# A change to a kernel

A Trainium2 kernel in raw Bass. Each change is traced through the code before it is run; then its result is given, and at the end why.

## The inputs

From the reference program:

~~~python
D_MODEL = 1024
BATCH = 1
SEQ = 512
DEPTH = 2
CHUNK = 64
LEFT_CHUNKS = 8
BAND = LEFT_CHUNKS + 1
N_HEADS = 16
HEAD_DIM = D_MODEL // N_HEADS
D_ATT = N_HEADS * HEAD_DIM
REL_CLIP = 128
N_REL = 2 * REL_CLIP + 1
D_RNN = ((4 * D_MODEL // 3 + 127) // 128) * 128
RNN_BLOCKS = 16
RNN_BLOCK_DIM = D_RNN // RNN_BLOCKS
CONV_WIDTH = 4
LRU_C = 8.0
D_FF = ((8 * D_MODEL // 3 + 127) // 128) * 128
EPS = 1e-6
IN_SPLITS = (D_RNN, 2 * D_RNN, 2 * D_RNN + D_ATT, 2 * D_RNN + 2 * D_ATT,
             2 * D_RNN + 3 * D_ATT, 2 * D_RNN + 3 * D_ATT + D_MODEL)
D_IN = 2 * D_RNN + 3 * D_ATT + 2 * D_MODEL
kernel_name = "hybrid_rglru_chunkattn_macaron"
_drawn_inputs = setup_inputs
def setup_inputs(seed: int = 0) -> dict:
    key = jax.random.key(seed)
    ks = jax.random.split(key, 32)
    nrm = lambda k, shape, scale: jax.random.normal(k, shape, jnp.float32) * scale
    gain = lambda k, shape: 1.0 + 0.02 * jax.random.normal(k, shape, jnp.float32)
    u = jax.random.uniform(ks[9], (DEPTH, D_RNN), jnp.float32, minval=0.9, maxval=0.999)
    a0 = u ** (1.0 / LRU_C)
    return {
        "x": nrm(ks[0], (BATCH, SEQ, D_MODEL), 1.0),
        "norm_ffn1": gain(ks[1], (DEPTH, D_MODEL)),
        "ffn1_w_gate": nrm(ks[2], (DEPTH, D_MODEL, D_FF), D_MODEL ** -0.5),
        "ffn1_w_up": nrm(ks[3], (DEPTH, D_MODEL, D_FF), D_MODEL ** -0.5),
        "ffn1_w_down": nrm(ks[4], (DEPTH, D_FF, D_MODEL), D_FF ** -0.5),
        "norm_mix": gain(ks[5], (DEPTH, D_MODEL)),
        "w_in": nrm(ks[6], (DEPTH, D_MODEL, D_IN), D_MODEL ** -0.5),
        "gate_bias": nrm(ks[7], (DEPTH, 2 * D_MODEL), 0.01),
        "conv_w": nrm(ks[8], (DEPTH, CONV_WIDTH, D_RNN), CONV_WIDTH ** -0.5),
        "conv_b": nrm(ks[10], (DEPTH, D_RNN), 0.01),
        "rg_w_a": nrm(ks[11], (DEPTH, RNN_BLOCKS, RNN_BLOCK_DIM, RNN_BLOCK_DIM), RNN_BLOCK_DIM ** -0.5),
        "rg_b_a": nrm(ks[12], (DEPTH, D_RNN), 0.01),
        "rg_w_x": nrm(ks[13], (DEPTH, RNN_BLOCKS, RNN_BLOCK_DIM, RNN_BLOCK_DIM), RNN_BLOCK_DIM ** -0.5),
        "rg_b_x": nrm(ks[14], (DEPTH, D_RNN), 0.01),
        "rg_lambda": jnp.log(a0) - jnp.log1p(-a0),
        "w_up_a": nrm(ks[15], (DEPTH, D_RNN, D_MODEL), D_RNN ** -0.5),
        "q_gain": gain(ks[16], (DEPTH, HEAD_DIM)),
        "k_gain": gain(ks[17], (DEPTH, HEAD_DIM)),
        "rel_table": nrm(ks[18], (DEPTH, N_HEADS, N_REL), 0.1),
        "w_up_b": nrm(ks[19], (DEPTH, D_ATT, D_MODEL), D_ATT ** -0.5),
        "w_out": nrm(ks[20], (DEPTH, D_MODEL, D_MODEL), D_MODEL ** -0.5),
        "norm_ffn2": gain(ks[21], (DEPTH, D_MODEL)),
        "ffn2_w_gate": nrm(ks[22], (DEPTH, D_MODEL, D_FF), D_MODEL ** -0.5),
        "ffn2_w_up": nrm(ks[23], (DEPTH, D_MODEL, D_FF), D_MODEL ** -0.5),
        "ffn2_w_down": nrm(ks[24], (DEPTH, D_FF, D_MODEL), D_FF ** -0.5),
    }
def setup_inputs(seed=0):
    import zlib
    import numpy as np
    out = dict(_drawn_inputs(seed))
    spreads = {}
    factors = {'norm_ffn1': 4.392,
     'norm_mix': 5.79,
     'gate_bias': 8.0,
     'rg_b_a': 23.293,
     'rg_b_x': 8.0,
     'q_gain': 8.0,
     'k_gain': 8.0,
     'rel_table': 7.362,
     'norm_ffn2': 4.984,
     'conv_b': 3.129}
    for name, (base, spread) in spreads.items():
        noise = np.random.default_rng([zlib.crc32(name.encode()), seed]).standard_normal(out[name].shape)
        drawn = base * np.exp(spread * noise) if base else spread * noise
        out[name] = __import__('jax').numpy.asarray(drawn.astype(out[name].dtype))
    for name, factor in factors.items():
        out[name] = (out[name] * factor).astype(out[name].dtype)
    return out
~~~

## The kernel

This version passes the check below. Parts that the changes do not touch are left out, as marked.

~~~python
from contextlib import ExitStack
import numpy as np
import concourse.bass as bass
from concourse import mybir
F32, F32R = mybir.dt.float32, mybir.dt.float32r
ACT, ALU = mybir.ActivationFunctionType, mybir.AluOpType
P = 128
D, S, DEPTH = 1024, 512, 2
HEADS, HD, CHUNK = 16, 64, 64
REL_CLIP, CONV, LRU_C, EPS = 128, 4, 8.0, 1e-6
RNN = ((4 * D // 3 + P - 1) // P) * P
RB = RNN // 16
FF = ((8 * D // 3 + P - 1) // P) * P
KD, KR, KF, KS = D // P, RNN // P, FF // P, S // P
PAIR = 2 * P
TURNS = FF // PAIR
SLOTS, AHEAD = 4, 3
HALF = S // 2
# ... lines 19 to 25 stand in the diff
IDLE_TURNS = (16, 4)
CW = 4 * PAIR
XR0, YR0, Q0 = 0, RNN, 2 * RNN
K0, V0, G0 = Q0 + D, Q0 + 2 * D, Q0 + 3 * D
NB = RNN // RB
REST, MAIN = P - RB, KR
GROUPS = [[0, 1], [2, 3], [4, 5, 11], [6, 7, 12, 13], [8, 14, 9, 15, 10]]
GATED = [b for group in GROUPS for b in group]
HELD = 4
ORDER = np.concatenate([np.r_[t * RB:(t + 1) * RB, MAIN * RB + t * REST:MAIN * RB + (t + 1) * REST] for t in range(KR)])
def pieces(b):
    first, last = (b - MAIN) * RB, (b - MAIN + 1) * RB
    return [(t, RB + max(first - t * REST, 0), RB + min(last - t * REST, REST), max(t * REST - first, 0))
            for t in range(first // REST, (last - 1) // REST + 1)]
def rest_of(t):
    return [b for b in range(MAIN, NB) if any(p[0] == t for p in pieces(b))]
def moved(l, b, step):
    turn = (b - MAIN) % step
    return 16 * (sum(len(pieces(n)) for n in range(MAIN + turn, b + 1, step))
                 + l * sum(len(pieces(n)) for n in range(MAIN + turn, NB, step)))
def gates_through(l, b):
    return l * 2 * NB + 2 * (GATED.index(b) + 1)
G8 = [(0, 4), (4, 8)]
G22 = [(0, 4), (4, 8), (8, 12), (12, 16), (16, 20), (20, 22)]
G11A = [(0, 4), (4, 8), (8, 11)]
# ... lines 51 to 57 stand in the diff
def ring_at(l, f):
    return l * CHUNKS + f * (FFN_CHUNKS + MIX_CHUNKS)
PAR, NPAR = {}, 0
for _name, _n in (("ffn1_next", KD), ("mix", KD), ("ffn2", KD), ("gate", 2 * KD), ("conv_w", CONV * KR),
                  ("conv_b", KR), ("b_a", NB), ("b_x", NB), ("lam", KR), ("q_gain", 1), ("k_gain", 1)):
    PAR[_name] = NPAR
    NPAR += _n
RELW = 2 * REL_CLIP + 1
RELPAD = 3 * P - 1
RELROW = 5 * P
SCRATCH = 2048
# ... lines 69 to 84 left out
    def step(self, sem, by=1):
        self.all[self.names[id(sem)]].n += by
# ... lines 87 to 89 left out
    def now(self, sem, back=0):
        self.step(sem, -back)
        v = self.all[self.names[id(sem)]].n
        self.step(sem, back)
        return v
    def next(self, sem, by=1):
        self.step(sem, by)
        return self.now(sem)
def trunk(nc, x_in, w_gate1, w_up1, w_down1, w_in, rg_band, w_up_a, w_up_b, w_out, w_gate2, w_up2, w_down2,
# ... lines 99 to 102 left out
    with ctx:
        def sb(name, shape, dt=F32):
            return ctx.enter_context(nc.sbuf_tensor(name, shape, dt))
        def views(*parts):
            made = []
            with ExitStack() as scope:
                for n, (name, shape, dt) in enumerate(parts):
                    made.append(scope.enter_context(nc.sbuf_tensor(name, shape, dt)))
            return made
# ... lines 112 to 125 left out
        h_hi, h_lo = views(("h_hi", [P, KD, S], F32R), ("h_lo", [P, KD, S], F32R))
        y_tok, = views(("y_tok", [P, KS, D], F32))
        sb("h_and_y_tok", [P, 2, KD, S])
        raw = sb("raw", [P, SLOTS, CW])
        whi, wlo = sb("whi", [P, SLOTS, CW], F32R), sb("wlo", [P, SLOTS, CW], F32R)
        tmp = sb("tmp", [P, 2, S])
        square = sb("square", [P, 2, S])
        rstd = square[:, 0, :]
        rstd_mix = sb("rstd_mix", [P, S])
        square_hi, square_lo = sb("square_hi", [P, 2, S], F32R), sb("square_lo", [P, 2, S], F32R)
        R = KR * S
        act_hi, act_lo, gate, _ = views(("act_hi", [P, KF, S], F32R), ("act_lo", [P, KF, S], F32R),
                                        ("gate", [P, 2, S], F32), ("pad_f", [P, 2048 - 8], F32))
# ... lines 139 to 147 stand in the diff
        u2, s1 = square[:, 1, :], rstd_mix[:, :]
        u, u_parts, _, rest_u = views(("u", [P, KR, S], F32), ("u_parts", [P, 2, KR, S], F32R),
                                      ("pad_r_gate", [P, R], F32), ("rest_u", [P, 2, 2, S], F32R))
        _, i_and_r = views(("pad_u", [P, 2 * R], F32), ("i_and_r", [P, 2, KR, S], F32))
        u_hi, u_lo = u_parts[:, 0, :, :], u_parts[:, 1, :, :]
        i_gate, r = i_and_r[:, 0, :, :], i_and_r[:, 1, :, :]
        block_u = [square_hi, square_lo, rest_u[:, 0, :, :], rest_u[:, 1, :, :]]
        block_gates = [tmp, square]
        _, scan, y = views(("pad_a", [P, R], F32), ("scan", [P, KR, S], F32), ("y", [P, KR, S], F32))
        ya_hi, _, ya_lo = views(("ya_hi", [P, KR, S], F32R), ("pad_b", [P, 2 * R], F32), ("ya_lo", [P, KR, S], F32R))
        TRI, N = P * (KS * (KS + 1) // 2), KD * S
        q, k, ya_out, gb_out, v, p0, p1, pt0, band2, pt1_tail = views(
# ... lines 160 to 162 left out
        o_hi, o_lo = views(("o_hi", [P, KD, S], F32R), ("o_lo", [P, KD, S], F32R))
        _, m_hi, m_lo = views(("pad_h", [P, 4 * N], F32), ("m_hi", [P, KD, S], F32R), ("m_lo", [P, KD, S], F32R))
        x_tok, _, rel_t = views(("x_tok", [P, KS, D], F32), ("pad_r", [P, 4 * N + KS * D + 3 * TRI - KS * D], F32),
# ... lines 166 to 172 left out
        hi_made, lo_made, chunk_begun = sem("hi_made"), sem("lo_made"), sem("chunk_begun")
        raw_loaded = [sem(f"raw_loaded{s}") for s in range(SLOTS)]
        for_act, for_dve = sem("for_act"), sem("for_dve")
        bank_read = [sem(f"bank_read{b}") for b in range(8)]
        silu_made = sem("silu_made")
# ... lines 178 to 197 left out
        counted = {
            "hi_made": hi_made, "lo_made": lo_made, "chunk_begun": chunk_begun, "for_act": for_act,
            "silu_made": silu_made, "for_dve": for_dve, "square_made": square_made, "square_used": square_used, "square_split": square_split, "norm_hi": norm_hi, "norm_split": norm_split,
# ... lines 201 to 214 left out
        product, sum_made, sum_lo = sem("product"), sem("sum_made"), sem("sum_lo")
        held_loaded = [sem(f"held_loaded{n}") for n in range(4)]
        gate_scaled = sem("gate_scaled")
        t_step, t_made, t_high, t_split = sem("t_step"), sem("t_made"), sem("t_high"), sem("t_split")
        counted.update({"product": product, "sum_made": sum_made, "sum_lo": sum_lo, "gate_scaled": gate_scaled,
# ... lines 220 to 232 left out
        STARTS = {"lo_made": SLOTS}
# ... lines 234 to 237 left out
        def laid(kind, *banks):
            return {(kind, t): b for t, b in enumerate(banks)}
# ... lines 240 to 247 left out
        def score_at(t, e, i):
            b = {3: 2 * e + 1, 2: 2 * e, 1: TURN_BANK[2][e] if t else 2 * e + 1, 0: 2 * e}[i]
            at = 3 * P if i == 0 and t else 0
            return b, slice(at, at + (i + 1) * P)
        block = ctx.enter_context(nc.Block())
        @block.sync
        def _(sp):
            C = counts()
            place = [0]
            lows = [SLOTS]
            low_of_slot = [0] * SLOTS
            def load(src, shape, held=P, low=None):
                s = place[0] % SLOTS
                place[0] += 1
                if low_of_slot[s]:
                    sp.wait_ge(lo_made, low_of_slot[s])
                if low is None:
                    lows[0] += 1
                    low = lows[0]
                low_of_slot[s] = low
                n = int(np.prod(shape))
                dst = raw[0:held, s, 0:n].rearrange("p (a b) -> p a b", a=shape[0])
                sp.dma_start(dst, src).then_inc(raw_loaded[s], 16)
            def rows(w, kt):
                return w.rearrange("l (k p) n -> p (l k) n", p=P)
            def pairs(w, kt, l, col, n_pairs, groups):
                v_ = rows(w, kt)
                for j in range(n_pairs):
                    for a, b in (groups[j] if isinstance(groups[0], list) else groups):
                        load(v_[:, bass.ds(l * kt + a, b - a), col + j * PAIR:col + (j + 1) * PAIR], (b - a, PAIR))
            def ffn(w_gate, w_up, w_down, l, f, behind_first=None):
                g_, u_ = rows(w_gate, KD), rows(w_up, KD)
                if behind_first:
                    for w, (a, b), parts in ((g_, G8[0], (0, 1)), (u_, G8[0], (2,)), (g_, G8[1], ()), (u_, G8[1], ())):
                        load(w[:, bass.ds(l * KD + a, b - a), 0:PAIR], (b - a, PAIR))
                        for part in parts:
                            behind_first(part)
                else:
                    for w in (g_, u_):
                        for a, b in G8:
                            load(w[:, bass.ds(l * KD + a, b - a), 0:PAIR], (b - a, PAIR))
                def held(n, dst, j, g):
                    a, b = G8[g]
                    sp.dma_start(dst.rearrange("p (a b) -> p a b", a=b - a),
                                 g_[:, bass.ds(l * KD + a, b - a), j * PAIR:(j + 1) * PAIR]
# ... lines 293 to 301 stand in the diff
                    held(2, w_a22[:, :], j + 1, 1)
# ... lines 303 to 311 stand in the diff
                sp.wait_ge(u_split, l * KR + pieces(b)[-1][0] + 1)
                if b - MAIN >= HELD:
                    sp.wait_ge(for_act, KD + gates_through(l, b - HELD))
                for t, first, last, to in pieces(b):
                    sp.dma_start(block_u[slot][to:to + last - first, :, :].bitcast(F32),
                                 u_parts[first:last, :, t, :].bitcast(F32)).then_inc(u_moved[slot], 16)
            def gates_move(l, b):
                sp.wait_ge(gate_made, gates_through(l, b))
                for t, first_row, last_row, to in pieces(b):
                    sp.dma_start(i_and_r[first_row:last_row, :, t, :],
                                 block_gates[(b - MAIN) % 2][to:to + last_row - first_row, :, :]
                                 ).then_inc(gates_moved[(b - MAIN) % 2], 16)
            def x_in_tiles(part):
                x_t = x_in.rearrange("b (t p) d -> p (b t) d", p=P)
                at = slice(X_PARTS[part][0] * P, X_PARTS[part][1] * P)
                for n in range(2):
                    toks = slice(n * KS // 2, (n + 1) * KS // 2)
                    sp.dma_start(x_tok[:, toks, at], x_t[:, toks, at]).then_inc(x_loaded[2 * part + n], 16)
            for l in range(DEPTH):
                final = l == DEPTH - 1
                if l:
                    sp.wait_ge(par_free, l)
                    sp.dma_start(par[:, :].rearrange("p (a n) -> p a n", a=1),
                                 params.rearrange("l p n -> p l n")[:, bass.ds(l, 1), :]).then_inc(par_loaded, 16)
# ... lines 336 to 338 left out
                def gate_weights(n):
                    first = 2 * RB * sum(len(group) for group in GROUPS[:n])
                    last = first + 2 * RB * len(GROUPS[n])
                    load(bands[:, bass.ds(l, 1), first:last], (1, last - first), RB)
                def half_pair(base, j, g):
                    a, b = G8[g]
                    load(win[:, bass.ds(l * KD + a, b - a), base + j * PAIR:base + (j + 1) * PAIR], (b - a, PAIR))
                def last_tile(base):
                    load(win[:, bass.ds(l * KD, KD), base + (KR - 1) * P:base + KR * P], (KD, P))
                pairs(w_in, KD, l, XR0, 3, G8)
                gate_weights(0)
                pairs(w_in, KD, l, XR0 + 3 * PAIR, 1, G8)
                gate_weights(1)
                pairs(w_in, KD, l, XR0 + 4 * PAIR, 1, G8)
# ... lines 353 to 375 left out
                pairs(w_in, KD, l, G0, KD // 2, G8)
                pairs(w_up_a, KR, l, 0, KD // 2, UP_A)
                pairs(w_in, KD, l, Q0, KD, G8)
                sp.wait_ge(band_masked, C.next(band_masked))
                sp.wait_ge(rel_stored, 32)
                def band_of(head):
                    n = head % BANDS_HELD
                    rows_ = rel_band[:, :, :].rearrange("h p n -> p h n")[:, bass.ds(l * HEADS + head, 1), :]
                    for p_, w_ in ((0, S - CHUNK), (CHUNK, S)):
                        sp.dma_start(bias_of[n][p_:p_ + CHUNK, 0:w_].rearrange("p (a n) -> p a n", a=1),
# ... lines 386 to 388 left out
                for half in range(2):
                    for a in range(0, KD, 2):
                        load(win[:, bass.ds(l * KD + a, 2), V0 + half * S:V0 + (half + 1) * S], (2, S))
                up_b = rows(w_up_b, KD)
                for t in range(KD + 1):
                    if t < KD:
                        load(win[:, bass.ds(l * KD, KD), G0 + (KD + t) * P:G0 + (KD + t + 1) * P], (KD, P))
                    else:
                        load(up_b[:, bass.ds(l * KD, 4), 0:PAIR], (4, PAIR))
                    if t >= 2:
                        sp.wait_ge(exp_made, C.next(exp_made, 2 * KS))
# ... lines 400 to 402 left out
                load(up_b[:, bass.ds(l * KD + 4, 4), 0:PAIR], (4, PAIR))
                for j in range(1, KD // 2):
                    for a, b in G8:
                        load(up_b[:, bass.ds(l * KD + a, b - a), j * PAIR:(j + 1) * PAIR], (b - a, PAIR))
                pairs(w_out, KD, l, 0, KD // 2, G8)
# ... lines 408 to 410 left out
            for c, (a, b) in enumerate(ENDS):
                for n in range(2):
                    sp.wait_ge(out_made[n], c + 1)
                    sp.dma_start(out_t[:, n * half:(n + 1) * half, a * P:b * P],
                                 y_tok[:, n * half:(n + 1) * half, a * P:b * P]).then_inc(out_stored, 16)
            sp.wait_ge(out_stored, 2 * len(ENDS) * 16)
        @block.gpsimd
        def _(pool):
            C = counts()
            nc.gpsimd.memset(soft[:, 0, :], 0.0).then_inc(lo_made, SLOTS)
            nc.gpsimd.memset(soft[:, 1, :], 0.0).then_inc(square_used, 2)
            nc.gpsimd.memset(ident[:, :], 0.0).then_inc(consts_made, 1)
            nc.gpsimd.memset(ones[:, :].bitcast(F32), 1.0).then_inc(chunk_begun, AHEAD)
            nc.gpsimd.memset(ones_head[:, :].bitcast(F32), 0.0).then_inc(consts_made, 1)
            pool.wait_ge(consts_made, 2)
            nc.gpsimd.affine_select(out=ident[:, :], in_=ident[:, :], compare_op=ALU.not_equal, fill=1.0, base=0,
# ... lines 427 to 432 left out
            def lo(src):
                s = ring[0] % SLOTS
                ring[0] += 1
                pool.wait_ge(hi_made, ring[0])
                nc.gpsimd.tensor_tensor(wlo[:, s, :], src, whi[:, s, :].bitcast(F32), ALU.subtract
                                        ).then_inc(lo_made, 1)
            def plain(n):
                for _ in range(n):
                    lo(raw[:, place[0] % SLOTS, :])
                    place[0] += 1
            def ffn():
# ... lines 444 to 455 stand in the diff
                plain(MIX_CHUNKS)
                ffn()
        @block.scalar
        def _(act):
            C = counts()
            place, at = [0], [0]
            def ring(n=1):
                for _ in range(n):
                    s = place[0] % SLOTS
                    place[0] += 1
                    act.wait_ge(raw_loaded[s], C.next(raw_loaded[s], 16))
                    rounded(raw[:, s, :])
# ... lines 468 to 472 left out
            def rounded_held(n, src):
                act.wait_ge(held_loaded[n], C.next(held_loaded[n], 16))
                rounded(src)
            def rounded_sum(base, n, src):
                act.wait_ge(sum_made, base + n)
                rounded(src)
# ... lines 479 to 507 left out
            def ffn(gains, ends=False, first=None, behind=None, ahead=2):
                sum_high()
                ring(ahead - 1)
                for j in (T3, T2, T1, T4):
                    act.wait_ge(t_made, C.next(t_made))
                    nc.scalar.activation(t_hi[:, j, :, :], tf[:, j, :, :], ACT.Copy).then_inc(t_high, C.made(t_high))
                rstd_from(4)
                if first:
                    first()
                for m in range(2):
                    C.step(bank_read[m])
                    act.wait_ge(bank_read[m], C.now(bank_read[m]))
                    nc.scalar.activation(gates4[:, m, :], gates4[:, m, :], ACT.Silu
                                         ).then_inc(silu_made, C.made(silu_made))
# ... lines 522 to 531 stand in the diff
                    for _ in range(n):
                        hi_of(act_hi[:, turned_to[0], :], act_raw[:, turned_to[0], :])
                        turned_to[0] += 1
# ... lines 535 to 540 stand in the diff
                                         ).then_inc(bank_read[GATE_BANKS[0]], C.made(bank_read[GATE_BANKS[0]]))
                    C.step(product, PARTS - 1)
                    for b in GATE_BANKS[1:]:
# ... lines 544 to 579 stand in the diff
                    ring(len(G22) - (AHEAD if ends and j == KD // 2 - 1 else 0))
                    for t in (2 * j, 2 * j + 1):
                        if ends:
                            C.step(bank_read[4 + t % 4])
                        else:
                            renewed(t, 4 + t % 4, gains(t))
            act.preload_act_table_set("natural_log_exp_and_others")
            act.dma_start(next_gain[:, :], first_gain).then_inc(gain_loaded, 16)
            act.dma_start(par[:, :].rearrange("p (a n) -> p a n", a=1),
                          params.rearrange("l p n -> p l n")[:, 0:1, :]).then_inc(par_loaded, 16)
            act.dma_start(rel_t[:, RELPAD:RELPAD + RELW], rel_rev).then_inc(rel_loaded, 16)
# ... lines 591 to 620 left out
            def bands_made():
                act.wait_ge(rel_stored, 16)
                act.dma_start(rel_band[:, :, :], bass.AP(rel_rows, P - 1, [[RELROW, DEPTH * HEADS], [-1, P], [1, S]])
                              ).then_inc(rel_stored, 16)
            for l in range(DEPTH):
# ... lines 626 to 666 left out
                def decayed(first, last):
                    for m in range(first, last):
# ... lines 669 to 813 left out
                for t in range(KD):
                    for g, parts in enumerate(zip(*pt)):
                        for e, part in enumerate(parts):
# ... lines 817 to 845 left out
            for c, (a, b) in enumerate(ENDS):
# ... lines 847 to 850 left out
        def _(dve):
# ... lines 852 to 885 left out
            def lo_sum(c, src):
                dve.wait_ge(hi_made, c + 1)
                nc.vector.tensor_tensor(wlo[:, c % SLOTS, :], src, whi[:, c % SLOTS, :].bitcast(F32), ALU.subtract
                                        ).then_inc(sum_lo, C.made(sum_lo))
            def tees(gain):
# ... lines 891 to 894 left out
                b11, b12 = hx[:, 0:KD // 2, 0:HALF], hx[:, 0:KD // 2, HALF:S]
                b21, b22 = hx[:, KD // 2:KD, 0:HALF], hx[:, KD // 2:KD, HALF:S]
# ... lines 897 to 905 left out
            def t_low(j, made):
                dve.wait_ge(t_high, C.now(t_high) + made)
                nc.vector.tensor_tensor(t_lo[:, j, :, :], tf[:, j, :, :], t_hi[:, j, :, :].bitcast(F32), ALU.subtract
                                        ).then_inc(t_split, C.made(t_split))
            def ffn(l, f, gain, ends=False, behind=None):
                def halved(part):
                    return part.rearrange("p (m n) -> p m n", m=2)
                def sums_held(unit):
                    for n in (1, 2, 0):
                        dve.wait_ge(held_loaded[n], C.next(held_loaded[n], 16))
                    nc.vector.tensor_tensor(w_s1[:, :], w_a21[:, :], w_a22[:, :], ALU.add
                                            ).then_inc(sum_made, C.made(sum_made))
                    dve.wait_ge(sum_made, C.now(sum_made))
                    nc.vector.tensor_tensor(w_s2[:, :], w_s1[:, :], w_a11[:, :], ALU.subtract
                                            ).then_inc(sum_made, C.made(sum_made))
# ... lines 921 to 933 stand in the diff
                    for t in range(first, last):
                        lo_of(act_lo[:, t, :], act_raw[:, t, :], act_hi[:, t, :])
                base = ring_at(l, f) + 4
                for m in range(2):
                    dve.wait_ge(for_dve, C.next(for_dve))
# ... lines 939 to 956 stand in the diff
                                            ).then_inc(sum_made, C.made(sum_made))
                    lo_sum(base + RING_S3, w_a21[:, :])
                    p1, p6, p2, p5, p7, p3, p4 = GATE_BANKS
                    def added(dst, b, other):
                        return nc.vector.tensor_tensor(halved(dst) if dst is u2 or dst is u4 else dst,
                                                       halved(ps[:, b, :]), halved(other), ALU.add)
                    def scaled(tiles, toks):
                        nc.vector.tensor_tensor(gates4[:, tiles, toks], gates4[:, tiles, toks],
                                                square[:, 0:1, toks].to_broadcast([P, 2, HALF]), ALU.mult
                                                ).then_inc(gate_scaled, C.made(gate_scaled))
                    left, right = slice(0, HALF), slice(HALF, S)
                    first, second = slice(0, 2), slice(2, 4)
                    C.step(product)
                    dve.wait_ge(product, C.next(product))
                    dve.wait_ge(bank_read[p1], C.next(bank_read[p1]))
                    added(u2, p6, s1).then_inc(bank_read[p6], C.made(bank_read[p6]))
                    lo_sum(base + RING_S4, w_s2[:, :])
                    dve.wait_ge(product, C.next(product))
                    added(gates4[:, first, left], p2, s1).then_inc(bank_read[p2], C.made(bank_read[p2]))
                    dve.wait_ge(bank_read[p2], C.now(bank_read[p2]))
                    scaled(first, left)
                    if (l, f, unit) == (0, 0, 0):
                        dve.wait_ge(rel_stored, 16)
                    dve.wait_ge(product, C.next(product))
                    added(u4, p5, u2).then_inc(bank_read[p5], C.made(bank_read[p5]))
                    dve.wait_ge(product, C.next(product))
                    dve.wait_ge(bank_read[p5], C.now(bank_read[p5]))
                    added(gates4[:, second, right], p7, u4)
                    added(u2, p7, u2).then_inc(bank_read[p7], C.made(bank_read[p7]))
                    dve.wait_ge(bank_read[p7], C.now(bank_read[p7]))
                    scaled(second, right)
                    dve.wait_ge(product, C.next(product))
# ... lines 989 to 1017 stand in the diff
                    dve.wait_ge(for_dve, C.next(for_dve))
                    nc.vector.scalar_tensor_tensor(x[:, t, :], ps[:, 4 + t % 4, :], 0.5, x[:, t, :], ALU.mult, ALU.add
                                                   ).then_inc(bank_read[4 + t % 4], C.made(bank_read[4 + t % 4]))
                    if ends:
                        for c in {KD - 3: (0, 1), KD - 1: (2, 3)}.get(t, ()):
                            a, b = ENDS[c]
                            dve.wait_ge(end_turned[1], c + 1)
                            nc.vector.tensor_copy(y_tok[:, KS // 2:KS, a * P:b * P], end_block(1, c)
                                                  ).then_inc(out_made[1], 1)
                    else:
# ... lines 1028 to 1035 left out
            def squares_added(first, last):
                for t in range(first, last):
# ... lines 1038 to 1056 left out
            for l in range(DEPTH):
# ... lines 1058 to 1244 left out
                def inverted(blocks):
                    at = slice(min(blocks), max(blocks) + 1)
# ... lines 1247 to 1319 left out
        def _(pe):
# ... lines 1321 to 1323 left out
            def chunk():
                s = place[0] % SLOTS
                place[0] += 1
                pe.wait_ge(lo_made, C.next(lo_made))
                begun[0] = False
                return s
            def sum_chunk(made):
                s = place[0] % SLOTS
                place[0] += 1
                pe.wait_ge(sum_lo, made)
# ... lines 1334 to 1349 left out
            def pair(groups, kt, banks, hi, lo, ready, wait, behind=None):
                for g, (a, z) in enumerate(groups):
                    s = chunk()
                    for m, b in enumerate(banks):
                        if g == 0:
                            bank_free(b)
                        for kk in range(a, z):
                            if wait and m == 0:
                                pe.wait_ge(split_lo, C.next(split_lo))
                            ins = tile_product(b, *columns(s, (kk - a) * PAIR, m), hi[:, kk, :], lo[:, kk, :],
# ... lines 1360 to 1401 left out
            def opened(banks, a, z, wait):
                s = chunk()
                for m, b in enumerate(banks):
                    if a == 0:
                        pe.wait_ge(bank_read[b], C.now(bank_read[b]))
                    for kk in range(a, z):
                        if wait and m == 0:
                            pe.wait_ge(split_lo, C.next(split_lo))
                        ins = tile_product(b, *columns(s, (kk - a) * PAIR, m), h_hi[:, kk, :], h_lo[:, kk, :],
# ... lines 1411 to 1416 left out
            def strassen():
                low, high = slice(0, KD // 2), slice(KD // 2, KD)
                left, right = slice(0, HALF), slice(HALF, S)
                def seventh(s, b, x_hi, x_lo):
                    pe.wait_ge(bank_read[b], C.now(bank_read[b]))
                    for m in range(2):
                        to = ps[:, b, m * HALF:(m + 1) * HALF]
                        for kk in range(KD // 2):
                            w_hi, w_lo = columns(s, kk * PAIR, m)
                            ins = pe.matmul(to, w_hi, x_lo[:, kk, :], start=m == kk == 0, stop=False)
                            if not begun[0]:
                                ins.then_inc(chunk_begun, C.made(chunk_begun))
                                begun[0] = True
                            pe.matmul(to, w_hi, x_hi[:, kk, :], start=False, stop=False)
                            ins = pe.matmul(to, w_lo, x_hi[:, kk, :], start=False,
                                            stop=m == 1 and kk == KD // 2 - 1)
                    ins.then_inc(product, C.made(product))
                    C.step(bank_read[b])
                def of_h(k, toks):
                    return h_hi[:, k, toks], h_lo[:, k, toks]
                def of_t(j, split):
                    pe.wait_ge(t_split, C.now(t_split) + split)
                    return t_hi[:, j, :, :], t_lo[:, j, :, :]
                sums = C.now(sum_lo)
                p1, p6, p2, p5, p7, p3, p4 = GATE_BANKS
                seventh(chunk(), p1, *of_h(low, left))
                seventh(sum_chunk(sums + 1), p6, *of_t(T2, 1))
                seventh(chunk(), p2, *of_h(high, left))
                seventh(sum_chunk(sums + 2), p5, *of_t(T1, 2))
                seventh(sum_chunk(sums + 3), p7, *of_t(T3, 3))
                seventh(sum_chunk(sums + 4), p3, *of_h(high, right))
                seventh(chunk(), p4, *of_t(T4, 4))
                C.step(sum_lo, 4)
            def ffn(ends=False, begins=False):
                C.step(rstd_made)
                if begins:
                    opened((0, 1), *G8[0], True)
                    x_turned(2)
                    opened((2, 3), *G8[0], False)
                    opened((0, 1), *G8[1], True)
                    opened((2, 3), *G8[1], False)
                else:
                    pair(G8, KD, (0, 1), h_hi, h_lo, for_dve, True)
# ... lines 1460 to 1468 stand in the diff
                         ending if ends and j == KD // 2 - 1 else None)
            def turning(times, n):
                for _ in range(times):
                    pe.transpose(ps[:, 0, n * P:(n + 1) * P], ident[:, :], ident[:, :])
            pe.wait_ge(consts_made, 5)
            turning(IDLE_TURNS[0], 0)
            def x_turned(part):
                for n in range(KS):
                    if n % 2 == 0:
                        pe.wait_ge(x_loaded[2 * part + n // 2], 16)
                    for t in range(*X_PARTS[part]):
# ... lines 1480 to 1490 left out
            for l in range(DEPTH):
# ... lines 1492 to 1496 left out
                def columns_turned(g):
                    if g == 0:
                        pe.wait_ge(rstd_made, C.next(rstd_made))
                        pe.wait_ge(bank_read[1], C.now(bank_read[1]))
                        for n in range(KS):
                            at = slice(n * P, (n + 1) * P)
# ... lines 1503 to 1505 left out
                def xr(t, **how):
                    pair(G8, KD, (BANK["xr", t], BANK["xr", t + 1]), h_hi, h_lo, for_dve, t == 0, **how)
                def yr(t, **how):
                    pair(G8, KD, (BANK["yr", t], BANK["yr", t + 1]), h_hi, h_lo, for_dve, False, **how)
                def gates(group):
                    s = chunk()
                    for n, b in enumerate(group):
# ... lines 1513 to 1547 left out
                for t in range(0, KD, 2):
                    pair(G8, KD, (BANK["g", t], BANK["g", t + 1]), h_hi, h_lo, for_dve, False)
# ... lines 1550 to 1561 left out
                for t in range(0, 2 * KD, 2):
                    pair(G8, KD, (BANK["qk", t], BANK["qk", t + 1]), h_hi, h_lo, for_dve, False)
                    if t:
                        head_sums(t - 2)
                def scores(t, blocks):
                    for i in blocks:
# ... lines 1568 to 1571 left out
                        for e in range(2):
                            b, part = score_at(t, e, i)
                            head = slice(e * HD, (e + 1) * HD)
# ... lines 1575 to 1579 left out
                for half in range(2):
                    for a in range(0, KD, 2):
                        s = chunk()
                        for t in range(KS):
# ... lines 1584 to 1586 left out
                            for kk in (a, a + 1):
                                at = (kk - a) * S
                                tok = slice(t * P, (t + 1) * P)
# ... lines 1590 to 1628 left out
                def weighted(t):
                    for b in (*TURN_BANK[0], *TURN_BANK[1], OUT_BANK):
                        pe.wait_ge(bank_read[b], C.now(bank_read[b]))
                    for g, (_, _, keys) in enumerate(TURNED):
# ... lines 1633 to 1654 left out
                for m in range(2):
                    b = mix_bank(UB_T + m)
                    pe.wait_ge(bank_read[b], C.now(bank_read[b]))
                    for kk in range(*G8[0]):
                        tile_product(b, *columns(s, kk * PAIR, m), o_hi[:, kk, :], o_lo[:, kk, :], kk == 0, False)
                s = chunk()
                pe.wait_ge(bank_read[OUT_BANK], C.now(bank_read[OUT_BANK]))
                for m in range(2):
                    b = mix_bank(UB_T + m)
                    for kk in range(*G8[1]):
                        ins = tile_product(b, *columns(s, (kk - G8[1][0]) * PAIR, m), o_hi[:, kk, :], o_lo[:, kk, :],
# ... lines 1666 to 1668 left out
                for t in range(2, KD, 2):
                    pair(G8, KD, (mix_bank(UB_T + t), mix_bank(UB_T + t + 1)), o_hi, o_lo, for_dve, False)
                for t in range(0, KD, 2):
                    pair(G8, KD, (mix_bank(OUT_T + t), mix_bank(OUT_T + t + 1)), m_hi, m_lo, for_dve, t == 0)
# ... lines 1673 to 1710 left out
~~~

## The check

Each version is built for the chip and then run in the instruction-level simulator with its race detector on. The run must end, and the outputs must be finite and agree with the reference within bounds. A version can fail by a data race, a semaphore race, a deadlock, NaN or inf, wrong values, a read of memory that it has not written, or a refusal by the build. The simulator fills memory that was never written with NaN and refuses most reads of bytes that still belong to an earlier tile.

## Change 1, to the kernel above

~~~diff
--- before.py
+++ after.py
@@ -19,7 +19,8 @@
 FIRST = 2
 UNITS = (KF - FIRST) // 4
 PARTS = 7
-RING_A11, RING_S2, RING_A12, RING_S1, RING_S3, RING_S4, RING_A22 = range(PARTS)
+UPS = 4
+RING_A11, RING_S2, RING_A12, RING_S1, RING_S3, RING_S4, RING_A22 = range(UPS, UPS + PARTS)
 T1, T2, T3, T4 = range(4)
 GATE_BANKS = (0, 1, 2, 6, 0, 1, 2)
 UP_BANKS = ((4, 5), (3, 7))
@@ -51,7 +52,7 @@
 G11B = [(0, 3), (3, 6), (6, 9), (9, 11)]
 UP_A = [G11A, G11A, G11B, G11B]
 XR_CHUNKS = (KR // 2) * len(G8) + 1
-UNIT_CHUNKS = PARTS + 4
+UNIT_CHUNKS = UPS + PARTS
 FFN_CHUNKS = 4 + UNITS * UNIT_CHUNKS + (KD // 2) * len(G22)
 MIX_CHUNKS = 2 * XR_CHUNKS + len(GROUPS) + sum(map(len, UP_A)) + 2 * KD + 2 * KD + KD + KD + KD
 CHUNKS = 2 * FFN_CHUNKS + MIX_CHUNKS
@@ -139,9 +140,8 @@
         _, act_raw, gates4, u4 = views(("pad_act_hi", [P, KF, S], F32), ("act_raw", [P, KF, S], F32),
                                        ("gates4", [P, 4, S], F32), ("u4", [P, S], F32))
         u4 = u4[:, :]
-        w_a22, t_hi, t_lo, w_s1, w_s2 = views(("w_a22", [P, CW], F32), ("t_hi", [P, 4, 4, HALF], F32R),
-                                              ("t_lo", [P, 4, 4, HALF], F32R), ("w_s1", [P, CW], F32),
-                                              ("w_s2", [P, CW], F32))
+        w_a22, w_s1, w_s2, t_hi, t_lo = views(("w_a22", [P, CW], F32), ("w_s1", [P, CW], F32), ("w_s2", [P, CW], F32),
+                                              ("t_hi", [P, 4, 4, HALF], F32R), ("t_lo", [P, 4, 4, HALF], F32R))
         _, hx, tf, w_a11, w_a21 = views(("pad_hx", [P, KF + FIRST, S], F32), ("hx", [P, KD, S], F32),
                                         ("tf", [P, 4, 4, HALF], F32), ("w_a11", [P, CW], F32), ("w_a21", [P, CW], F32))
         w_a12 = tmp[:, :, :].rearrange("p a n -> p (a n)")
@@ -293,9 +293,12 @@
                                  ).then_inc(held_loaded[n], 16)
                 for unit in range(UNITS):
                     j = 1 + 2 * unit
+                    for n in (j, j + 1):
+                        for a, b in G8:
+                            load(u_[:, bass.ds(l * KD + a, b - a), n * PAIR:(n + 1) * PAIR], (b - a, PAIR))
                     if unit:
                         sp.wait_ge(sum_lo, ((2 * l + f) * UNITS + unit) * 4)
-                        sp.wait_ge(lo_made, lows[0] - 4)
+                        sp.wait_ge(lo_made, lows[0] - UPS)
                     else:
                         sp.wait_ge(chunk_begun, AHEAD + ring_at(l, f) + (2 if behind_first else 1))
                     held(1, w_a21[:, :], j + 1, 0)
@@ -303,9 +306,6 @@
                     held(0, w_a11[:, :], j, 0)
                     held(3, w_a12, j, 1)
                     lows[0] += 3
-                    for n in (j, j + 1):
-                        for a, b in G8:
-                            load(u_[:, bass.ds(l * KD + a, b - a), n * PAIR:(n + 1) * PAIR], (b - a, PAIR))
                 pairs(w_down, KF, l, 0, KD // 2, G22)
             def u_moves(l, b):
                 slot = (b - MAIN) % HELD
@@ -444,12 +444,12 @@
                 plain(4)
                 for unit in range(UNITS):
                     base = ring[0]
+                    plain(UPS)
                     lo(w_a11[:, :])
                     ring[0] = base + RING_A12
                     lo(w_a12)
                     ring[0] = base + RING_A22
                     lo(w_a22[:, :])
-                    plain(4)
                 plain((KD // 2) * len(G22))
             for l in range(DEPTH):
                 ffn()
@@ -522,10 +522,9 @@
                 for m in range(2):
                     C.step(bank_read[2 + m])
                 sums = C.now(sum_made)
-                rounded_held(0, w_a11[:, :])
-                rounded_sum(sums, 2, w_s2[:, :])
-                rounded_held(3, w_a12)
+                ring(AHEAD)
                 def silu(tiles, toks):
+                    act.wait_ge(gate_scaled, C.next(gate_scaled))
                     nc.scalar.activation(gates4[:, tiles, toks], gates4[:, tiles, toks], ACT.Silu
                                          ).then_inc(silu_made, C.made(silu_made))
                 def act_high(n):
@@ -535,6 +534,13 @@
                 turned_to = [0]
                 for unit in range(UNITS):
                     last = unit == UNITS - 1
+                    ring()
+                    for banks in UP_BANKS:
+                        for b in banks:
+                            C.step(bank_read[b])
+                    rounded_held(0, w_a11[:, :])
+                    rounded_sum(sums, 2, w_s2[:, :])
+                    rounded_held(3, w_a12)
                     rounded_sum(sums, 1, w_s1[:, :])
                     act.wait_ge(product, C.next(product))
                     nc.scalar.activation(s1, ps[:, GATE_BANKS[0], :], ACT.Copy
@@ -544,36 +550,26 @@
                         C.step(bank_read[b])
                     rounded_sum(sums, 3, w_a21[:, :])
                     rounded_sum(sums, 4, w_s2[:, :])
-                    act.wait_ge(gate_scaled, C.next(gate_scaled))
                     silu(slice(0, 2), slice(0, HALF))
                     rounded_held(2, w_a22[:, :])
                     ring()
-                    act.wait_ge(gate_scaled, C.next(gate_scaled))
                     silu(slice(2, 4), slice(HALF, S))
                     ring()
-                    act.wait_ge(gate_scaled, C.next(gate_scaled))
-                    silu(slice(0, 2), slice(HALF, S))
-                    ring()
-                    act.wait_ge(gate_scaled, C.next(gate_scaled))
-                    silu(slice(2, 4), slice(0, HALF))
-                    ring()
+                    if last:
+                        ring()
+                        act_high(2)
+                        silu(slice(0, 2), slice(HALF, S))
+                        act_high(2)
+                        silu(slice(2, 4), slice(0, HALF))
+                    else:
+                        silu(slice(0, 2), slice(HALF, S))
+                        ring()
+                        silu(slice(2, 4), slice(0, HALF))
                     C.step(sum_made, 4)
                     sums = C.now(sum_made)
-                    for banks in UP_BANKS:
-                        for b in banks:
-                            C.step(bank_read[b])
-                    if not last:
-                        rounded_held(0, w_a11[:, :])
-                        rounded_sum(sums, 2, w_s2[:, :])
-                        rounded_held(3, w_a12)
+                act_high(2)
                 act.wait_ge(product, C.now(product))
-                act_high(6)
-                ring()
-                act_high(6)
-                ring()
-                act_high(8)
-                ring()
-                act_high(2)
+                act_high(KF - 6)
                 if behind:
                     behind()
                 for j in range(KD // 2):
@@ -921,13 +917,14 @@
                 def third_sum():
                     nc.vector.tensor_tensor(w_a21[:, :], w_a11[:, :], w_a21[:, :], ALU.subtract
                                             ).then_inc(sum_made, C.made(sum_made))
-                def up_scaled(m, t, b):
+                def up_scaled(t, b):
                     dve.wait_ge(for_dve, C.next(for_dve))
                     nc.vector.tensor_tensor(act_raw[:, t, :], ps[:, b, :], rstd, ALU.mult
                                             ).then_inc(bank_read[b], C.made(bank_read[b]))
-                def up_gated(m, t, b, silus):
+                def up_gated(t, m, silus):
                     dve.wait_ge(silu_made, silus)
-                    dve.wait_ge(bank_read[b], C.now(bank_read[b]))
+                    for b in (2, 3, *UP_BANKS[0], *UP_BANKS[1]):
+                        dve.wait_ge(bank_read[b], C.now(bank_read[b]))
                     nc.vector.tensor_tensor(act_raw[:, t, :], act_raw[:, t, :], gates4[:, m, :], ALU.mult
                                             ).then_inc(to_split, C.made(to_split))
                 def act_low(first, last):
@@ -939,18 +936,23 @@
                     nc.vector.tensor_tensor(gates4[:, m, :], ps[:, m, :], rstd, ALU.mult
                                             ).then_inc(bank_read[m], C.made(bank_read[m]))
                 t_low(T1, 3)
-                sums_held(0)
                 t_low(T3, 1)
-                third_sum()
-                lo_sum(base + RING_S2, w_s2[:, :])
                 t_low(T4, 4)
                 C.step(t_high, 4)
                 for m in range(2):
-                    up_scaled(m, m, 2 + m)
+                    up_scaled(m, 2 + m)
                 for m in range(2):
-                    up_gated(m, m, 2 + m, C.next(silu_made))
+                    up_gated(m, m, C.next(silu_made))
+                sums_held(0)
+                third_sum()
                 for unit in range(UNITS):
                     last = unit == UNITS - 1
+                    t = FIRST + UPS * unit
+                    for m in range(2):
+                        up_scaled(t + m, UP_BANKS[0][m])
+                    lo_sum(base + RING_S2, w_s2[:, :])
+                    for m in range(2):
+                        up_scaled(t + 2 + m, UP_BANKS[1][m])
                     lo_sum(base + RING_S1, w_s1[:, :])
                     dve.wait_ge(held_loaded[3], C.next(held_loaded[3], 16))
                     nc.vector.tensor_tensor(w_s2[:, :], w_a12, w_s2[:, :], ALU.subtract
@@ -989,29 +991,21 @@
                     added(gates4[:, first, right], p3, u4).then_inc(bank_read[p3], C.made(bank_read[p3]))
                     dve.wait_ge(bank_read[p3], C.now(bank_read[p3]))
                     scaled(first, right)
+                    if last:
+                        act_low(0, 2)
                     dve.wait_ge(product, C.next(product))
                     added(gates4[:, second, left], p4, u2).then_inc(bank_read[p4], C.made(bank_read[p4]))
                     dve.wait_ge(bank_read[p4], C.now(bank_read[p4]))
                     scaled(second, left)
+                    if last:
+                        act_low(2, 4)
+                    for m in range(4):
+                        up_gated(t + m, m, C.next(silu_made, 4) - 1 if m == 0 else C.now(silu_made))
                     base += UNIT_CHUNKS
-                    silus = C.next(silu_made, 4)
-                    if last:
-                        act_low(0, 9)
-                    else:
+                    if not last:
                         sums_held(unit + 1)
                         third_sum()
-                    for n, banks in enumerate(UP_BANKS):
-                        t = FIRST + 4 * unit + 2 * n
-                        for m in range(2):
-                            up_scaled(2 * n + m, t + m, banks[m])
-                        for m in range(2):
-                            up_gated(2 * n + m, t + m, banks[m], silus - 1 + n)
-                        if n == 0:
-                            if last:
-                                act_low(9, 18)
-                            else:
-                                lo_sum(base + RING_S2, w_s2[:, :])
-                act_low(18, KF)
+                act_low(4, KF)
                 if behind:
                     behind()
                 for t in range(KD):
@@ -1460,9 +1454,9 @@
                     pair(G8, KD, (2, 3), h_hi, h_lo, for_dve, False,
                          lambda g: g == 0 and summed(4))
                 for unit in range(UNITS):
-                    strassen()
                     for banks in UP_BANKS:
                         pair(G8, KD, banks, h_hi, h_lo, for_dve, False)
+                    strassen()
                 C.step(t_split, 4)
                 for j in range(KD // 2):
                     pair(G22, KF, (4 + 2 * (j % 2), 5 + 2 * (j % 2)), act_hi, act_lo, for_dve, j == 0,
~~~

### Trace

1. Diff, in order.
 - Constants: `UPS = 4`. The seven ring offsets become 4..10. `UNIT_CHUNKS` stays 11.
 - Views: the act_hi alias is reordered to w_a22, w_s1, w_s2, t_hi, t_lo. The hx/tf/w_a11/w_a21 alias is unchanged.
 - SP: four up-weight loads per unit now precede the held loads, and the wait is `lows[0] - UPS`.
 - Pool: `plain(UPS)` precedes the three held lows.
 - ACT: `ring(AHEAD)` is taken before the loop. The held roundings move inside the unit. `act_high` is split 2, 2, 2, 16.
 - DVE: `up_scaled` of a unit's first pair moves before its sums' lows, and that of the second pair before its S1, S3 and S4 lows. `up_gated` moves to the unit's end, and `sums_held`/`third_sum` also move.
 - PE: the `UP_BANKS` pairs precede `strassen()`.

2. Sizes: FF = 2816, so KF = 22, UNITS = 5, KD = 8. CW = 1024 fp32 = 4096 B, and one [S] tile is 2048 B. A `views` call closes its scope, so consecutive calls start at the same base.

3. Ring numbering. PE takes up chunks 1-4, then A11 (5), S2 (6), A12 (7), S1 (8), S3 (9), S4 (10), A22 (11). DVE issues lo_sum in the order S2, S1, S3, S4, and PE waits sums+1..+4 in that order. Pool's order is four plain, A11, A12, A22. SP adds 4 and then 3 to `lows`, so `lows[0] - UPS` is the low of the previous unit's A22. ACT takes 3 before the loop, then 1 + 7 + 3 per unit, so it stays three ahead. All five agree.

4. Does the new order deadlock in unit 0? ACT rounding S2 (chunk 6) needs PE to have begun chunk 3, the first of banks (3, 7). Bank 3 is freed by `up_scaled(1, 3)`, which DVE issues before `lo_sum(base + RING_S2, ...)`. Chunks 1 and 2 need the plain lows, and chunk 1 also banks 4 and 5 free. SP's up loads before the `chunk_begun` wait depend only on the lows of the first four loads. `sums_held(0)` follows two gated tiles whose silus ACT issues before `ring(AHEAD)`. No cycle is seen.

5. Is act_hi overwritten too early in the last unit? Tiles 0-1 are w_a22 (0..4096), 2-3 w_s1, 4-5 w_s2, 6-13 t_hi, 14-21 t_lo; 12288 + 32768 = 45056 B = 22 tiles. The first `act_high(2)` follows the third `ring()` after A22, that is chunk 14. With chunk_begun seeded at 3, that rounding needs PE to have begun chunk 11. PE begins it after `pe.wait_ge(lo_made, ...)` for A22, hence after Pool read w_a22, and after all four sum_lo waits, hence after the reads of w_s1 and w_s2. Tiles 6-21 follow `act.wait_ge(product, C.now(product))`, the end of p4. The body of `hi_of` is left out. The reorder of this alias closes on those lines.

6. Does DVE's `act_low(0, 2)` stall the last unit? It needs ACT's first `act_high(2)`. That needs chunk 11 begun, so bank 2 must be free (read by `added(..., p2, s1)`, earlier) and A22 must be lowered. Neither depends on act_low. The silu that follows needs `scaled(first, right)`, which precedes act_low. This proceeds.

7. Silu counts in a unit: the order is (0:2 left), (2:4 right), (0:2 right), (2:4 left). Tile m = 0 waits for the third, the others for the fourth. Both halves of each tile are covered.

8. Now the moved writes to act_raw. What shares its bytes? `act_raw` starts after `pad_act_hi` of 22 tiles, at tile 22. `pad_hx` is KF + FIRST = 24 tiles, so hx occupies tiles 24-31, tf 32-39, w_a11 40-41, w_a21 42-43. In act_raw indices, hx = 2..9, tf = 10..17, w_a11 = 18..19, w_a21 = 20..21.

9. Units by hand, with `t = FIRST + UPS * unit`.
 - Unit 0 writes act_raw 2..5 = hx 0..3. The tees have read hx and produced tf, which t_low has already read. This is plausible; the hi_of lines are left out.
 - Unit 2 writes 10..13 and unit 3 writes 14..17, both in tf. Its readers, ACT's t_hi copies, DVE's t_low and the tees themselves, finished before the loop.
 - Unit 4 writes 18..21, exactly w_a11 and w_a21.

10. What is live there at the start of unit 4? At the end of unit 3 (`not last`), DVE runs `sums_held(4)` and `third_sum()`. w_a11 now holds A11 of unit 4 and w_a21 holds S3. Still to come are ACT's `rounded_held(0, w_a11[:, :])`, Pool's `lo(w_a11[:, :])`, ACT's `rounded_sum(sums, 3, w_a21[:, :])` and DVE's `lo_sum(base + RING_S3, w_a21[:, :])`. The removed code ran unit 4's `up_scaled` after strassen, when both were dead. The new code runs it first.

11. Is DVE's write of act_raw[18] ordered with the A11 readers? `up_scaled` waits only `for_dve`, PE's finish of the m = 0 tile in chunk 2. ACT's rounding of A11 (chunk 5) waits for held_loaded and for chunk 2 begun. Chunk 2 begun does not mean that ACT has read, and PE's chunk 2 waits on nothing from A11. Pool's read waits for hi_made of chunk 5, and nothing makes DVE wait for that before `up_scaled(18, 4)` and `up_scaled(19, 5)`. The first DVE wait on a hi_made past chunk 5 is inside `lo_sum(base + RING_S2, ...)`, after both writes. So write and reads are unordered.

12. And w_a21? `up_scaled(20, 3)` and `up_scaled(21, 7)` wait for `for_dve` of the second pair. ACT's S3 rounding needs sum_made (already met), the p1 product and chunk 6 begun, and chunk 6 needs the S2 low, issued before those two writes. Nothing ties it to the writes' completion. DVE's own `lo_sum(base + RING_S3, ...)` certainly follows the writes in program order, so it subtracts from up-projection values instead of S3. `up_scaled` itself is a tensor_tensor into SBUF, legal as before.

13. The reverse damage is bounded: the held loads for unit 4 precede its `sums_held`, so they do not overwrite act_raw 18..21.

14. Weighing. Unit 4 of the first FFN, layer 0, puts DVE writes on w_a11 and w_a21 while ACT and Pool still must read them, with no semaphore between. The wrong S3 low is certain in value too, but values are only compared at the end; the race detector meets the unordered write and read during the run. The ring, semaphore counts and act_hi alias hold up. The forecast is a data race over w_a11 (act_raw 18-19), with wrong numbers behind it.

Verdict before the run: it fails with a data race (chance of passing: 3 in 100).

### Result

The version read memory that it had not written, or went out of bounds.

~~~text
RuntimeError: Attempt to read data for sbuf tensor w_a11 (id: 50) accessed memory that's potentially conflicting with
  - act_raw (line 111, 
~~~

## Trying a fix

Steps 10 and 11 found it: the cut message's w_a11 and act_raw are tiles 18-19, written before ACT and Pool read A11; step 12 adds w_a21. The last unit's `up_scaled` must wait for those readers; banks 4, 5, 3, 7 can hold the products meanwhile.

~~~diff
--- before.py
+++ after.py
@@ -949,8 +949,8 @@
                     last = unit == UNITS - 1
                     t = FIRST + UPS * unit
-                    for m in range(2):
+                    for m in range(0 if last else 2):
                         up_scaled(t + m, UP_BANKS[0][m])
                     lo_sum(base + RING_S2, w_s2[:, :])
-                    for m in range(2):
+                    for m in range(0 if last else 2):
                         up_scaled(t + 2 + m, UP_BANKS[1][m])
                     lo_sum(base + RING_S1, w_s1[:, :])
@@ -1000,4 +1000,6 @@
                     if last:
                         act_low(2, 4)
+                        for m, b in enumerate(UP_BANKS[0] + UP_BANKS[1]):
+                            up_scaled(t + m, b)
                     for m in range(4):
                         up_gated(t + m, m, C.next(silu_made, 4) - 1 if m == 0 else C.now(silu_made))
~~~

The p4 product wait puts every reader of w_a11 and w_a21 before the four writes. Strassen uses only banks 0, 1, 2 and 6, so PE needs none of the held banks until w_down. The `for_dve` and `bank_read` counts keep their order, and `up_gated` still follows. The risk is a second fault in the reordered alias or the left-out helpers that the first one hid; it looks smaller than the chance of passing. Chance of passing: 83 in 100.

The patched version passed the check.

The run confirms that the patch cures the fault; the patched version was not run on a chip. Units 0 to 3 and PE's new order stay. The last unit gives up scaling its up products before the gate products, and banks 4, 5, 3 and 7 stay unread until after p4. In the cause, "written before ACT and Pool read A11" holds for this run alone: nothing ordered those reads either way, and on another schedule ACT's may come first.

## Why change 1 failed

A tile placed over another name's bytes may be written only after the last read due under the old name. Before the change, the last unit's `up_scaled` followed `dve.wait_ge(product, C.next(product))` for p4, and no held load of that FFN refilled the names after it.

A chip would be harmed (not run): DVE's own S3 low follows the writes to `w_a21` in its queue, so it subtracts from up-projection values.

The trace in hindsight. Steps 8 to 12 hold. Step 14 went wrong: "the race detector meets the unordered write and read during the run". It assumed that the race detector would object before any other check. The stated check also refuses "most reads of bytes that still belong to an earlier tile", and `w_a11` and `act_raw` are separate names over one range.

Step 12 already held a fact to weigh. `lo_sum(base + RING_S3, w_a21[:, :])` follows `up_scaled(t + 2 + m, UP_BANKS[1][m])` on the same engine, so a read through a displaced name is due on every schedule. On `w_a11` the order depends on timing, and the run refused a read there. The read on `w_a11` was a reason to weigh a refused read of memory beside a race. Step 14 noticed the certainty but treated it as wrong values compared only at the end.

The names still share bytes in the patched version, but the early writes on `w_a21` are gone as well: all four writes of the last unit come after the S3 low.

To carry over. When a write moves earlier across aliased SBUF names, compute which tiles overlap in each trip of the loop, the last included, and list every read still due under the old name. If one of those reads is ordered after the write by a wait, expect this simulator to refuse it even where other readers merely race.
